# Four-layer network with adaptive norms, FFNs, retention, pooling and attention mixers

A Trainium2 kernel in Tile, and a series of changes to it. Each change is traced through the code, then its result is given.

The kernel runs twelve sub-layers over 320 token columns (256 of a prompt, 64 of a sample), with the residual `self.x` and its scaled parts `xh` and `xl` kept in SBUF. Weights stream in chunks of eight 128×128 tiles through `raw` (six slots), are split into a rounded part and a remainder in `split` (four slots each), and `mm3` forms a product with them as three matmuls into PSUM. `sub_tiles` fixes the order of the weight tiles, and each sub-layer's loop must take them in that same order. From v = 2 on, the adaptive vectors `modv` are computed in steps that `ada_plan` spreads over the chunks, on VectorE (`"d"`) or on TensorE through the single PSUM slot of `adap` (`"a"`). Work between the projections is queued by tick with `at`, and data dependencies and slots order the engines.

## The inputs

The reference program's inputs, by name, type and shape:

~~~text
x_prompt: float32 [1, 256, 1024]
x_sample: float32 [1, 64, 1024]
c_prompt: float32 [1, 1024]
c_sample: float32 [1, 1024]
state_ret: float32 [2, 1, 4, 256, 512]
state_pool: float32 [1, 1, 15, 1024]
cache_att_k: float32 [1, 1, 256, 16, 64]
cache_att_v: float32 [1, 1, 256, 16, 64]
norm_g: float32 [4, 3, 1024]
ada_w: float32 [4, 1024, 9216]
ada_b: float32 [4, 9216]
ffn1_w_in: float32 [4, 1024, 5632]
ffn1_w_out: float32 [4, 2816, 1024]
ffn2_w_in: float32 [4, 1024, 5632]
ffn2_w_out: float32 [4, 2816, 1024]
ret_w_in: float32 [2, 1024, 6144]
ret_w_out: float32 [2, 2048, 1024]
ret_gn_g: float32 [2, 4, 512]
pool_w: float32 [1, 4, 256, 256]
pool_b: float32 [1, 1024]
pool_scale: float32 [1, 1024]
att_w_qkv: float32 [1, 1024, 3072]
att_w_o: float32 [1, 1024, 1024]
att_q_g: float32 [1, 64]
att_k_g: float32 [1, 64]
att_rel_bias: float32 [1, 16, 320]
~~~

## The kernel

This version passes the check below. Parts that the changes do not touch are left out, as marked.

~~~python
import heapq
from collections import deque
from contextlib import ExitStack
import numpy as np
import concourse.bass as bass
import concourse.tile as tile
from concourse import mybir
from concourse._compat import with_exitstack
F32 = mybir.dt.float32
F32R = mybir.dt.float32r
I32 = mybir.dt.int32
AF = mybir.ActivationFunctionType
ALU = mybir.AluOpType
AX = mybir.AxisListType
PSUM = bass.MemoryType.PSUM
P = 128
D = 1024
KT = D // P
NP_, NS = 256, 64
NT = NP_ + NS
SEQS = ((0, NP_), (NP_, NT))
TOKT = ((0, 128), (128, 256), (256, 320))
FULLT = ((0, 128), (128, 256), (192, 320))
NB = NT + 2
NPOOL = NB + 16
XW, TW = 352, 336
DEPTH = 4
DFF = 2816
FT = DFF // P
EPS = 1e-6
RH, RDK, RDV = 4, 256, 512
WINDOWS = (2, 4, 8, 16)
NBUF = 15
NPAIR = 8
HD = 64
REL_MIN, REL_MAX = -63, 256
NEG = -1e30
GAMMA = [1.0 - 2.0 ** (-5.0 - h) for h in range(RH)]
SUBS = []
for _i in range(DEPTH):
    SUBS += [("ffn1", _i), (("ret", "pool", "att")[_i % 3], _i), ("ffn2", _i)]
PE_STEP = 1
ROOM_IN = {"ffn": 0.72, "poo": 0.0, "att": 0.0}
ROOM_NORM = 0.23
ROOM_OUT = {"ffn": 0.6, "ret": 0.5, "poo": 0.0, "att": 0.0}
ROOM_RET = (1, 0, 0, 0, 0, 0, 0, 0, 0, 1, 2, 0)
AHEAD = 3
NRAW, NTWIN, NWIDE = 6, 24, 2
NSPLIT = AHEAD + 1
NORMED_FROM, NORMED_STEP = 8, 2
STAT_AT, SPREAD_AT = 5, 8
RET_DELAYS = (7, 8, 8, 4, 5, 8, 13, 2, 18, 14, 2, 20)
ATT_DELAYS = (3, 6, 8, 10, 12, 13, 14, 15)
ATT_GAP, V_DELAY = 3, 5
SHIFT_AT = 5
RET_EARLY, ATT_EARLY = (9,), (4,)
ATT_LATE = 5
JOINT = tuple((m, kt, h) for kt in range(6) for m, h in ((0, (0, 1)), (1, (0, 1)), (2, (0,))))
JOINT += tuple((m, kt, h) for m, h in ((0, (0, 1)), (1, (0, 1)), (2, (0,))) for kt in (6, 7))
JOINT += tuple((2, kt, (1,)) for kt in range(KT))
def sub_tiles(kind, layer):
    j = layer // 3
    out = []
    if kind in ("ffn1", "ffn2"):
        wi, wo = kind + "_w_in", kind + "_w_out"
        joint = kind == "ffn2" and layer % 3 == 1
        steps = tuple((m, kt, (0, 1)) for m in range(3 if joint else 0, FT) for kt in range(KT))
        for m, kt, halves in (JOINT if joint else ()) + steps:
            out += [(wi, layer, kt, i * DFF + m * P) for i in halves]
        for m in range(KT):
            for kt in range(FT):
                out.append((wo, layer, kt, m * P))
    elif kind == "ret":
        for h in range(RH):
            for base, n, w in ((0, 2, RDK), (D, 2, RDK), (2 * D, 4, RDV), (4 * D, 4, RDV)):
                for m in range(n):
                    for kt in range(KT):
                        out.append(("ret_w_in", j, kt, base + h * w + m * P))
        out += [("ret_w_out", j, kt, m * P) for m, kt in out_order(4 * RH, RET_EARLY)]
    elif kind == "pool":
        for g in range(4):
            for kt in range(2):
                for m in range(2):
                    out.append(("pool_w", (j, g), kt, m * P))
    else:
        for hp, part in att_columns():
            for base in ((0, D), (2 * D,))[part]:
                for kt in range(KT):
                    out.append(("att_w_qkv", j, kt, base + hp * P))
        out += [("att_w_o", j, kt, m * P) for m, kt in out_order(NPAIR, ATT_EARLY)]
    return out
def out_order(nk, early):
    cuts = (0, *early, nk)
    out = [(m, kt) for a, b in zip(cuts, cuts[1:]) for m in range(5) for kt in range(a, b)]
    return out + [(m, kt) for m in range(5, KT) for kt in range(nk)]
def att_columns():
    out = [(0, 0), (1, 0), (0, 1), (1, 1)]
    for hp in range(2, NPAIR):
        out += [(hp, 0)] if hp >= ATT_LATE else [(hp, 0), (hp, 1)]
    return out + [(hp, 1) for hp in range(ATT_LATE, NPAIR)]
def chunk_starts(subs):
    starts, n = [], 0
    for kind, layer in subs:
        starts.append(n)
        n += len(sub_tiles(kind, layer)) // 8
    return starts, n
def ada_plan(subs):
    starts, total = chunk_starts(subs)
    due, room = {}, [0.0] * total
    for n, (kind, layer) in enumerate(subs):
        w_in = {"ffn1": 44, "ffn2": 44, "ret": 48, "att": 24, "pool": 0}[kind]
        size = len(sub_tiles(kind, layer)) // 8
        due[3 * n + 2] = starts[n] + w_in
        if n + 1 < len(subs):
            ahead = 3 if kind in ("ffn1", "ffn2") else (size - w_in) * (KT - SHIFT_AT) // KT
            due[3 * n + 3] = starts[n] + max(w_in, size - ahead)
            due[3 * n + 4] = starts[n] + w_in
        for c in range(size):
            if 3 <= c < size - 2:
                own = ROOM_IN if c < w_in else ROOM_OUT
                room[starts[n] + c] = ROOM_RET[c % 12] if kind == "ret" and c < w_in else own[kind[:3]]
                if kind[:3] == "ffn" and c < 2 * NORMED_FROM:
                    joint = n and subs[n - 1][0] == "pool"
                    room[starts[n] + c] = 0.0 if n == 0 and c < 6 else 0.05 if joint else ROOM_NORM
    order = sorted(due, key=lambda v: (due[v], v))
    got = np.concatenate([[0.0], np.cumsum(room)])
    plan = {}
    on_pe, done = [], 0
    for v in order:
        if got[due[v] - 2] >= done + KT:
            for t in range(KT):
                done += 1
                c = max(1, int(np.searchsorted(got, done - 1e-6)) - 1)
                plan.setdefault(c, []).append(("d", v, t))
        else:
            on_pe.append(v)
    at = 1.0
    for i, v in enumerate(on_pe):
        rest = min((due[u] - 2 - at) / (KT / PE_STEP * (k + 1)) for k, u in enumerate(on_pe[i:]))
        for kt in range(0, KT, PE_STEP):
            plan.setdefault(int(at), []).append(("a", v, kt))
            at += max(0.0, rest)
    return plan
def ada_layout(subs):
    return {v: what for todo in ada_plan(subs).values() for what, v, _ in todo} | {0: "a", 1: "a"}
class Consts:
    def __init__(self):
        self.at, self.parts, self.n = {}, [], 0
    def add(self, name, a):
        a = np.asarray(a, np.float32).reshape(P, -1)
        self.at[name] = (self.n, self.n + a.shape[1])
        self.parts.append(a)
        self.n += a.shape[1]
def constants():
# ... lines 155 to 197 left out
CONSTS, TABLES = constants(), tables()
class Stream:
    def __init__(self, k, subs):
        self.k, self.nc = k, k.nc
        self.plan = ada_plan(subs)
# ... lines 203 to 218 left out
    def load(self):
        if self.next_load >= len(self.units):
            return
        u = self.units[self.next_load]
        self.next_load += 1
        t = self.k.raw.tile([P, 1024], F32, tag="raw", name="raw")
        src = self.k.wmain[u[1]] if u[0] == "m" else self.k.wada[u[1], u[2]]
        self.nc.sync.dma_start(out=t, in_=src)
        self.loaded.append((u, t))
    def take(self, u):
        got, t = self.loaded.popleft()
        assert got == u, (got, u)
        return t
    def split_hi(self, c):
        if c < self.total:
            t = self.take(("m", c))
            hi = self.k.split.tile([P, 1024], F32R, tag="hi", name="hi")
            self.nc.scalar.activation(out=hi, in_=t, func=AF.Copy)
            self.split_t[c] = [hi, t]
    def split_lo(self, c):
        if c < self.total:
            hi, t = self.split_t[c]
            lo = self.k.split.tile([P, 1024], F32R, tag="lo", name="lo")
            self.nc.vector.tensor_tensor(out=lo, in0=t, in1=hi.bitcast(F32), op=ALU.subtract)
            self.load()
            self.split_t[c][1] = lo
    def next_tile(self):
        return self.next_tiles(1)
# ... lines 247 to 266 left out
class Kernel:
    def __init__(self, ctx, tc, a, subs):
        self.tc, self.nc, self.a = tc, tc.nc, a
        self.subs = subs
        self.wmain, self.wada = a["wmain"], a["wada"]
        self.now, self.queued, self.queue = 0, 0, []
        self.rx_at = 0
        self.unfinished = self.hid = None
        one = self.one = ctx.enter_context(tc.tile_pool(name="one", bufs=1))
        self.raw = ctx.enter_context(tc.tile_pool(name="raw", bufs=NRAW))
        self.split = ctx.enter_context(tc.tile_pool(name="split", bufs=NSPLIT))
        self.mod = ctx.enter_context(tc.tile_pool(name="mod", bufs=4))
        self.small = ctx.enter_context(tc.tile_pool(name="small", bufs=2))
        self.twin = ctx.enter_context(tc.tile_pool(name="twin", bufs=NTWIN))
        self.wide = ctx.enter_context(tc.tile_pool(name="wide", bufs=NWIDE))
        self.mm = ctx.enter_context(tc.tile_pool(name="mm", bufs=2, space=PSUM))
        self.wk = ctx.enter_context(tc.tile_pool(name="wk", bufs=3, space=PSUM))
        self.adap = ctx.enter_context(tc.tile_pool(name="adap", bufs=1, space=PSUM))
        def load(name, shape):
            t = one.tile(shape, F32, tag=name, name=name)
            self.nc.sync.dma_start(out=t, in_=a[name])
            return t
        nc = self.nc
        self.ct = load("ct", [P, KT, 2])
        self.stream = Stream(self, subs)
        self.x = load("xt", [P, KT, NT])
        self.norm_g = load("norm_gt", [P, 3 * DEPTH, KT, 1])
        self.ada_b = load("ada_bt", [P, 9 * DEPTH, KT, 1])
        cst = load("cst", [P, CONSTS.n])
        one.tile([P, 8], F32, tag="line", name="line")
        self.ident, self.blk, self.ones = cst[:, 0:P], cst[:, P:P + 2], cst[:, P + 2:P + 3]
        self.own, self.rest = cst[:, P + 3:P + 4], cst[:, P + 4:P + 5]
        def load_late():
            self.cb = load("cb", [P, 2, D])
            self.at(10, lambda: nc.scalar.activation(out=self.cb, in_=self.cb, func=AF.Silu))
            tab = load("tab", [P, TABLES.n])
            self.vecs = load("vecs", [P, 52])
            def const(name, *dims):
                lo, hi = TABLES.at[name]
                ap = tab[:, lo:hi]
                return ap.rearrange("p (a b) -> p a b", b=dims[1]) if dims else ap
            self.cos, self.sin = const("cos"), const("sin")
            self.dec, self.kdec = const("dec", RH, 256), const("kdec", RH, 3)
            self.qdec = const("qdec", RH, NS)
        self.load_late = load_late
        self.junk = one.tile([P, D], F32, tag="junk", name="junk")
        self.xh = one.tile([P, KT, XW], F32R, tag="xh", name="xh")
        self.xl = one.tile([P, KT, XW], F32R, tag="xl", name="xl")
        self.rx = one.tile([P, NPOOL], F32, tag="rx", name="rx")
        self.acc = one.tile([P, 384], F32, tag="acc", name="acc")
        self.cpad = one.tile([P, KT, 32], F32, tag="cpad", name="cpad")
# ... lines 318 to 322 left out
    def mm3(self, out, hi, lo, xh, xl, start, stop):
        t = self.nc.tensor
        t.matmul(out=out, lhsT=hi, rhs=xh, start=start, stop=False)
        t.matmul(out=out, lhsT=hi, rhs=xl, start=False, stop=False)
        t.matmul(out=out, lhsT=lo, rhs=xh, start=False, stop=stop)
    def keep_going(self, n):
        ps = self.wk.tile([P, 512], F32, tag="wk", name="idle")
        for _ in range(n):
            self.nc.tensor.matmul(out=ps[:, 0:NT], lhsT=self.xh[:, 0, 0:P], rhs=self.xl[:, 0, 0:NT], start=True, stop=True)
    def banks(self):
        return self.mm.tile([P, 2, 512], F32, tag="mm", name="mm")
    def pair(self):
        t = self.banks()
        return t[:, 0], t[:, 1], t
    def bank(self):
        return self.banks()[:, 0]
    def four_banks(self):
        t = (self.banks(), self.banks())
        return [t[i % 2][:, i // 2] for i in range(4)]
    def spare_bank(self):
        return self.adap.tile([P, 512], F32, tag="ada", name="spare")
    def twins(self, name, dt=F32, n=2):
        return self.twin.tile([P, n, TW], dt, tag="twin", name=name)
    def single(self, name):
        return self.wide.tile([P, NT], F32, tag="wide", name=name)
    def parts(self, src):
        t = self.twins("part", F32R)
        hi, lo = t[:, 0, 0:NT], t[:, 1, 0:NT]
        self.nc.scalar.activation(out=hi, in_=src, func=AF.Copy)
        self.nc.vector.tensor_tensor(out=lo, in0=src, in1=hi.bitcast(F32), op=ALU.subtract)
        return hi, lo
    def parts_later(self, src, done):
        t = self.twins("part", F32R)
        hi, lo = t[:, 0, 0:NT], t[:, 1, 0:NT]
        self.nc.scalar.activation(out=hi, in_=src, func=AF.Copy)
        def rest():
            self.nc.vector.tensor_tensor(out=lo, in0=src, in1=hi.bitcast(F32), op=ALU.subtract)
            done((hi, lo))
        self.at(1, rest)
    def rsqrt(self, m, n):
        v = self.nc.vector
        y = self.small.tile([P, n], F32, tag=f"y{n}", name="y")
        hm = self.small.tile([P, n], F32, tag=f"hm{n}", name="hm")
        t = self.small.tile([P, n], F32, tag=f"nt{n}", name="nt")
# ... lines 367 to 374 left out
    def at(self, delay, f):
        self.queued += 1
        heapq.heappush(self.queue, (self.now + delay, self.queued, f))
    def after_norm(self, delay, f):
        self.at(max(delay, self.rx_at - self.now), f)
    def tick(self):
        self.now += 1
        while self.queue and self.queue[0][0] <= self.now:
            heapq.heappop(self.queue)[2]()
    def flush(self):
        while self.queue:
            heapq.heappop(self.queue)[2]()
    def ada_pe(self, v, kts):
        nc = self.nc
        for kt in kts:
            if kt == 0:
                self.ada_ps = self.adap.tile([P, 512], F32, tag="ada", name="ada")[:, 0:256]
            t = self.stream.take(("a", v, kt))
            for j in range(4):
                nc.tensor.matmul(out=self.ada_ps[32 * j:32 * j + 32, :], lhsT=self.cpad[:, kt, :],
                                 rhs=t[:, 256 * j:256 * j + 256], start=kt == 0, stop=kt == KT - 1)
            self.stream.load()
        if kts[-1] == KT - 1:
            tr = self.small.tile([P, KT, 32], F32, tag="adat", name="adat", bufs=1)
            nc.vector.transpose(out=tr.rearrange("p t s -> p (t s)"), in_=self.ada_ps)
            o = self.mod.tile([P, KT, 2], F32, tag=f"mod{v % 3}", name="mod")
            self.ada_end(v, o, tr[:, :, 0:2])
    def ada_dve(self, v, i):
        nc = self.nc
        if i == 0:
            self.modv[v] = self.mod.tile([P, KT, 2], F32, tag=f"mod{v % 3}", name="mod")
# ... lines 406 to 424 left out
    def operand_hi(self, n, t):
        g = self.modv[3 * n + 1]
        for s, (b, e) in enumerate(SEQS):
            self.nc.scalar.activation(out=self.xh[:, t, b:e], in_=self.x[:, t, b:e], func=AF.Copy,
                                      scale=g[:, t, s:s + 1])
    def operand_lo(self, n, t):
        g = self.modv[3 * n + 1]
        for s, (b, e) in enumerate(SEQS):
            self.nc.vector.scalar_tensor_tensor(
                out=self.xl[:, t, b:e], in0=self.x[:, t, b:e], scalar=g[:, t, s:s + 1],
                in1=self.xh[:, t, b:e].bitcast(F32), op0=ALU.mult, op1=ALU.subtract)
    def square(self, t):
        sq = self.acc if t == 0 else self.single("sq")
        self.nc.scalar.activation(out=sq[:, 0:NT], in_=self.x[:, t, :], func=AF.Square)
        return sq
    def add_square(self, t, sq):
        if t:
            self.nc.vector.tensor_tensor(out=self.acc[:, 0:NT], in0=self.acc[:, 0:NT], in1=sq[:, 0:NT], op=ALU.add)
    def shift_columns(self, n):
        nc = self.nc
        b = self.modv[3 * n]
        nc.scalar.activation(out=self.xh[:, :, NT:NB], in_=b, func=AF.Copy)
        nc.vector.tensor_tensor(out=self.xl[:, :, NT:NB], in0=b, in1=self.xh[:, :, NT:NB].bitcast(F32), op=ALU.subtract)
    def rstd(self, cols):
        ps = self.wk.tile([P, 512], F32, tag="wk", name="stat")
        for k, (b, e) in enumerate(cols):
            self.nc.tensor.matmul(out=ps[:, k:k + 1], lhsT=self.acc[:, b:e], rhs=self.ones, start=True, stop=True)
        m = self.small.tile([P, 3], F32, tag="m3", name="m3")
        self.nc.vector.tensor_scalar(out=m, in0=ps[:, 0:3], scalar1=1.0 / D, scalar2=EPS, op0=ALU.mult, op1=ALU.add)
        return self.rsqrt(m, 3)
    def begin(self, stat_at=STAT_AT, spread_at=SPREAD_AT):
        nc = self.nc
        st = {}
        def stat():
            st["y"] = self.rstd(tuple((P * k, P * k + P) for k in range(3)))
        def spread():
            y = st["y"]
            ps = self.wk.tile([P, 512], F32, tag="wk", name="rps")
            for k, (b, e) in enumerate(TOKT):
                nc.tensor.matmul(out=ps[:, b:e], lhsT=y[:, k:k + 1].to_broadcast([P, P]), rhs=self.ident[:, 0:e - b],
                                 start=True, stop=True)
            nc.vector.tensor_copy(out=self.rx[:, 0:NT], in_=ps[:, 0:NT])
        self.at(stat_at, stat)
        self.at(spread_at, spread)
        self.rx_at = self.now + spread_at
    def residual(self, n, m, ps, gain=None):
        nc = self.nc
        g = self.modv[3 * n + 2] if gain is None else gain
        for s, (b, e) in enumerate(SEQS):
            nc.vector.scalar_tensor_tensor(out=self.x[:, m, b:e], in0=ps[:, b:e], scalar=g[:, m, s:s + 1],
                                           in1=self.x[:, m, b:e], op0=ALU.mult, op1=ALU.add)
        self.finish_operand()
        self.after_residual(n, m)
    def after_residual(self, n, m):
        if n + 1 == len(self.subs):
            self.nc.scalar.dma_start(out=self.a["yt"][:, m], in_=self.x[:, m])
            return
        self.operand_hi(n + 1, m)
        sq = self.square(m)
        def rest():
            self.operand_lo(n + 1, m)
            self.add_square(m, sq)
        self.unfinished = rest
        if m == KT - 1:
            self.finish_operand()
        else:
            self.at(1, self.finish_operand)
    def finish_operand(self):
        f, self.unfinished = self.unfinished, None
        if f is not None:
            f()
    def project(self, ps, ncol=NB):
        for kt in range(KT):
            hi, lo = self.stream.next_tile()
            self.mm3(ps[:, 0:ncol], hi, lo, self.xh[:, kt, 0:ncol], self.xl[:, kt, 0:ncol], kt == 0, kt == KT - 1)
    def normed(self, ps):
        n = ps.shape[1]
        t = self.twins("twin", n=n)
        self.nc.vector.tensor_tensor(out=t[:, :, 0:NB], in0=ps[:, :, 0:NB],
                                     in1=self.rx[:, None, 0:NB].to_broadcast([P, n, NB]), op=ALU.mult)
        return [t[:, i] for i in range(n)]
    def shifted(self, t, func=AF.Identity):
        for s, (b, e) in enumerate(SEQS):
            self.nc.scalar.activation(out=t[:, b:e], in_=t[:, b:e], func=func, bias=t[:, NT + s:NT + s + 1])
        return t
    def normed_operand(self, n, nh, nl):
        nc = self.nc
        g, b = self.modv[3 * n + 1], self.modv[3 * n]
        def high(kt):
            u = self.single("normed")
            nc.vector.tensor_tensor(out=u, in0=self.x[:, kt], in1=self.rx[:, 0:NT], op=ALU.mult)
            for s, (c0, c1) in enumerate(SEQS):
                nc.scalar.activation(out=u[:, c0:c1], in_=u[:, c0:c1], func=AF.Identity, scale=g[:, kt, s:s + 1],
                                     bias=b[:, kt, s:s + 1])
            nc.scalar.activation(out=nh[:, kt], in_=u, func=AF.Copy)
            self.at(NORMED_STEP, lambda: nc.vector.tensor_tensor(out=nl[:, kt], in0=u, in1=nh[:, kt].bitcast(F32),
                                                                 op=ALU.subtract))
        for kt in range(KT):
            self.after_norm(self.rx_at - self.now + 3 + NORMED_STEP * kt, lambda kt=kt: high(kt))
    def ffn_evac(self, ps, hid, normed=False):
        nc = self.nc
        def combine(g, u, out):
            nc.vector.tensor_tensor(out=out, in0=u, in1=g, op=ALU.mult)
            self.parts_later(out, hid.append)
        if normed:
            t = self.twins("twin")
            g, u = t[:, 0, 0:NT], t[:, 1, 0:NT]
            nc.scalar.activation(out=g, in_=ps[0][:, 0:NT], func=AF.Silu)
            self.at(1, lambda: combine(g, ps[1][:, 0:NT], u))
            return
        if ps[2] is not None:
            g, u = self.normed(ps[2])
        else:
            t = self.twins("twin")
            g, u = t[:, 0], t[:, 1]
            for z, b in zip((g, u), ps):
                nc.vector.tensor_tensor(out=z[:, 0:NB], in0=b[:, 0:NB], in1=self.rx[:, 0:NB], op=ALU.mult)
        self.shifted(g, AF.Silu)
        self.shifted(u)
        self.at(2, lambda: combine(g[:, 0:NT], u[:, 0:NT], u[:, 0:NT]))
    def ffn_step(self, ps, kt, halves=(0, 1), operand=None):
        xh, xl = (t[:, kt] for t in operand or (self.xh[:, :, 0:NB], self.xl[:, :, 0:NB]))
        for i in halves:
            hi, lo = self.stream.next_tile()
            self.mm3(ps[i][:, 0:xh.shape[1]], hi, lo, xh, xl, kt == 0, kt == KT - 1)
    def ffn_joint(self, before):
        hid = self.hid = []
        self.begin(9, 11)
        ps = [self.pair(), self.pair(), [self.spare_bank(), None, None]]
        for m, kt, halves in JOINT:
            if m == 0:
                for f in before.get(kt, ()):
                    f()
            if halves == (1,) and kt == 0:
                ps[m][1] = self.wk.tile([P, 512], F32, tag="wk", name="half")
            self.ffn_step(ps[m], kt, halves)
            if kt == KT - 1 and 1 in halves:
                self.after_norm(1, lambda m=m: self.ffn_evac(ps[m], hid))
    def ffn(self, n):
        with self.tc.tile_pool(name=f"ffn{n}", bufs=1) as fp:
            self.ffn_in(fp, n)
            self.ffn_out(n)
    def ffn_in(self, fp, n):
# ... lines 568 to 572 left out
        operand = [fp.tile([P, KT, NT], F32R, tag=name, name=name) for name in ("nh", "nl")]
# ... lines 574 to 597 left out
    def retention(self, n, layer):
        nc, a, j = self.nc, self.a, layer // 3
        with self.tc.tile_pool(name=f"ret{n}", bufs=2) as rp:
            y1 = [None] * (4 * RH)
            self.begin()
            for h in range(RH):
                self.retention_head(rp, j, h, y1)
            self.out_projection(n, 4 * RH, RET_EARLY, y1)
    def retention_head(self, rp, j, h, y1):
        nc, a = self.nc, self.a
        q, k, v, g, o, on = [], [], [], [], [], []
        vt = rp.tile([P, 3, RDV], F32, tag="vt", name="vt", bufs=1)
        kd = rp.tile([P, 3, RDK], F32, tag="kd", name="kd", bufs=1)
        sd = rp.tile([P, 448 + 2 * NS], F32, tag="sd", name="sd", bufs=1)
        mv = self.small.tile([P, 3, 2], F32, tag="mv", name="mv")
        def wk():
            return self.wk.tile([P, 512], F32, tag="wk", name="wk")
        def linear(ps, dst):
            dst += [self.shifted(t) for t in self.normed(ps)]
        def gated(ps):
            g.extend(self.shifted(t, AF.Silu) for t in self.normed(ps))
        def rotate(z):
# ... lines 620 to 629 left out
            z[:] = [r0, r1]
        def halves(t):
            return ((0, P, 0),) if t < 2 else ((NS, P, NS), (NS, P, 0))
        def k_rows(ts):
            ps = wk()
            for i, t in enumerate(ts):
# ... lines 636 to 643 left out
        def v_rows(t):
            b, e = FULLT[t]
            ps = wk()
            for i in range(4):
                nc.tensor.transpose(out=ps[:, P * i:P * i + P], in_=v[i][:, b:e], identity=self.ident)
            for b, e, o in halves(t):
                nc.scalar.activation(out=vt[o:o + e - b, t, :], in_=ps[b:e, :], func=AF.Copy)
# ... lines 651 to 664 left out
        def attend(t):
            ps = wk()
            pairs = (((sd[:, 0:128], vt[:, 0]),), ((sd[:, 128:256], vt[:, 0]), (sd[:, 256:384], vt[:, 1])),
                     ((sd[:, 384:512], s0[:, 0]), (sd[:, 448:576], s0[:, 1]), (sd[:, 320:448], vt[:, 2])))[t]
            for i, (w, x) in enumerate(pairs):
                nc.tensor.matmul(out=ps, lhsT=w, rhs=x, start=i == 0, stop=i == len(pairs) - 1)
            o.append(ps)
            st = self.small.tile([P, 6], F32, tag="bn", name="bn")
            nc.vector.bn_stats(out=st, in_=ps)
            nc.vector.bn_aggr(out=mv[:, t, :], in_=st)
        def group_norm():
            m = self.small.tile([P, 3], F32, tag="gnm", name="gnm")
            nc.vector.tensor_scalar(out=m, in0=mv[:, :, 1], scalar1=EPS, scalar2=None, op0=ALU.add)
            y = self.rsqrt(m, 3)
            nb = self.small.tile([P, 3], F32, tag="gnb", name="gnb")
            nc.vector.scalar_tensor_tensor(out=nb, in0=mv[:, :, 0], scalar=-1.0, in1=y, op0=ALU.mult, op1=ALU.mult)
            for t in range(3):
                u = rp.tile([P, RDV], F32, tag="on", name="on", bufs=3)
# ... lines 683 to 694 left out
        def state_prompt(d):
            ps = wk()
            for t in range(2):
                nc.tensor.matmul(out=ps, lhsT=kd[:, t, P * d:P * d + P], rhs=vt[:, t], start=t == 0, stop=t == 1)
            st = rp.tile([P, RDV], F32, tag="st", name="st", bufs=2)
            nc.scalar.activation(out=st, in_=ps, func=AF.Copy)
            nc.gpsimd.dma_start(out=a["ret_p"][j, h, d], in_=st)
        def state_sample():
# ... lines 703 to 706 left out
            def store(d):
                st = rp.tile([P, RDV], F32, tag="st", name="st", bufs=2)
                nc.vector.scalar_tensor_tensor(out=st, in0=s0[:, d], scalar=float(GAMMA[h] ** 64), in1=ps[d],
                                               op0=ALU.mult, op1=ALU.add)
                nc.gpsimd.dma_start(out=a["ret_s"][j, h, d], in_=st)
            store(0)
            self.at(1, lambda: store(1))
        def columns(f):
            ps = self.banks()
            for i in range(2):
                self.project(ps[:, i])
            self.after_norm(1, lambda: f(ps))
        s0 = None
        def load_state():
            nonlocal s0
            s0 = rp.tile([P, 2, RDV], F32, tag="s0", name="s0", bufs=1)
            (nc.gpsimd if h else nc.sync).dma_start(out=s0, in_=a["s0"][j, h])
        self.at(12, load_state)
        for z in (q, k):
            columns(lambda ps, z=z: linear(ps, z))
            self.after_norm(1, lambda z=z: rotate(z))
        self.at(RET_DELAYS[0], lambda: k_rows((0, 1)))
        self.at(RET_DELAYS[1], scores)
        self.at(RET_DELAYS[2], lambda: k_rows((2,)))
        for _ in range(2):
            columns(lambda ps: linear(ps, v))
        for t in range(3):
            self.at(RET_DELAYS[3] + t, lambda t=t: v_rows(t))
            self.at(RET_DELAYS[4] + t, lambda t=t: attend(t))
        self.at(RET_DELAYS[5], group_norm)
        last = h == RH - 1
        for i in range(4):
            self.at(RET_DELAYS[6] + (1 if last else RET_DELAYS[7]) * i, lambda i=i: gate(i))
        for d in range(2):
            self.at(RET_DELAYS[8] + d if last else RET_DELAYS[9] + RET_DELAYS[10] * d, lambda d=d: state_prompt(d))
        self.at(RET_DELAYS[11], state_sample)
        for _ in range(2):
            columns(gated)
    def out_projection(self, n, nk, early, operands):
        ps = dict(enumerate((*self.four_banks(), self.spare_bank())))
        for i, (m, kt) in enumerate(out_order(nk, early)):
            hi, lo = self.stream.next_tile()
            if m == SHIFT_AT and kt == 0 and n + 1 < len(self.subs):
                self.shift_columns(n + 1)
            if operands[kt] is None:
                self.flush()
            if kt == 0 and m >= 5:
                ps[m] = self.bank()
            h, l = operands[kt]
            self.mm3(ps[m][:, 0:NT], hi, lo, h, l, kt == 0, kt == nk - 1)
            if kt == nk - 1:
                self.residual(n, m, ps[m])
    def old_rows(self):
        nc = self.nc
        buf = self.single("buf")[:, 0:KT * 16].rearrange("p (a b) -> p a b", b=16)
        nc.gpsimd.dma_start(out=buf, in_=self.a["buf"])
        def split():
            nc.scalar.activation(out=self.xh[:, :, NB:NPOOL], in_=buf, func=AF.Copy)
            nc.vector.tensor_tensor(out=self.xl[:, :, NB:NPOOL], in0=buf,
                                    in1=self.xh[:, :, NB:NPOOL].bitcast(F32), op=ALU.subtract)
        self.at(3, split)
    def pooling(self, n, layer):
# ... lines 769 to 771 left out
        with self.tc.tile_pool(name=f"pool{n}", bufs=1) as pp:
            def one(name, shape):
                return pp.tile(shape, F32, tag=name, name=name)
            g, b = self.modv[3 * n + 1], self.modv[3 * n]
            win = one("win", [P, 4, 448])
            nc.gpsimd.dma_start(out=win, in_=a["win"])
            gain, add = one("gain", [P, KT, 2]), one("add", [P, KT, 2])
            rows = one("rows", [P, KT, 2, NBUF])
            for s, (_, e) in enumerate(SEQS):
                v.tensor_tensor(out=gain[:, :, s], in0=self.modv[3 * n + 2][:, :, s], in1=self.vecs[:, 40:48],
                                op=ALU.mult)
                v.tensor_tensor(out=add[:, :, s], in0=gain[:, :, s], in1=self.vecs[:, 32:40], op=ALU.mult)
# ... lines 784 to 787 left out
            for q in range(2):
                ps[2, q] = self.wk.tile([P, 512], F32, tag="wk", name="pm")
# ... lines 790 to 804 left out
            for t in range(3):
                nc.scalar.activation(out=u[t][:, 0:512], in_=ps[t, 0], func=AF.Copy, scale=y[:, t:t + 1])
            for t in range(3):
                v.tensor_scalar(out=u[t][:, 512:D], in0=ps[t, 1], scalar1=y[:, t:t + 1], scalar2=None, op0=ALU.mult)
            if n + 1 < len(self.subs):
                self.shift_columns(n + 1)
            def mix(m):
                po = self.wk.tile([P, 512], F32, tag="wk", name="pw")
                for t, (w0, w1, b0, b1) in enumerate(((0, 256, 0, 256), (256, 384, 128, 256), (384, 448, 256, 320))):
                    nc.tensor.matmul(out=po[:, b0:b1], lhsT=u[t][:, P * m:P * m + P], rhs=win[:, m // 2, w0:w1],
                                     start=t != 1, stop=t != 0)
                self.residual(n, m, po, gain)
            cuts = (0, 3, 5, 7, KT)
            self.ffn_joint({kt: [lambda m=m: mix(m) for m in range(b, e)]
                            for kt, (b, e) in enumerate(zip(cuts, cuts[1:]))})
            rp = self.wk.tile([P, 512], F32, tag="wk", name="rps")
            for t, (c0, c1) in enumerate(TOKT):
                o = c0 - cols[t][0]
                nc.tensor.matmul(out=rp[:, c0:c1], lhsT=y[:, t:t + 1].to_broadcast([P, P]),
                                 rhs=self.ident[:, o:o + c1 - c0], start=True, stop=True)
            full = [P, KT, NBUF]
# ... lines 826 to 831 left out
    def attention(self, n, layer):
        nc, a = self.nc, self.a
        with self.tc.tile_pool(name=f"att{n}", bufs=2) as ap:
            o1 = [None] * NPAIR
            self.chain = 0
            self.begin()
            pairs = [self.attention_pair(ap, hp, o1) for hp in range(NPAIR)]
            for hp, part in att_columns():
                pairs[hp][part]()
            self.out_projection(n, NPAIR, ATT_EARLY, o1)
    def attention_pair(self, ap, hp, o1):
        nc, a = self.nc, self.a
        ts = nc.vector.tensor_scalar
        fb, fs, ck, cv, vt, pr, pt = (None,) * 7
        z = {}
        def start():
            nonlocal fb, fs, ck, cv, vt, pr, pt
            fb = ap.tile([P, 2, 384], F32, tag="fb", name="fb")
            nc.gpsimd.dma_start(out=fb, in_=a["fb"][:, hp])
            nc.gpsimd.memset(fb[0:64, :, 320:384], NEG)
            fs = ap.tile([P, 384], F32, tag="fs", name="fs")
# ... lines 853 to 855 left out
            ck = ap.tile([P, NP_], F32, tag="ck", name="ck")
            nc.gpsimd.dma_start(out=ck, in_=a["ckt"][:, hp])
            vt = ap.tile([P, 3, P], F32, tag="vt", name="vt")
            pr = ap.tile([P, 1152], F32, tag="pr", name="pr")
            pt = [pr[:, 384 * e:384 * e + 384] for e in range(3)]
        def old_values():
            nonlocal cv
            cv = ap.tile([P, 2, P], F32, tag="cv", name="cv")
            nc.gpsimd.dma_start(out=cv, in_=a["cv"][:, :, P * hp:P * hp + P])
        def wk():
            return self.wk.tile([P, 512], F32, tag="wk", name="wk")
        def linear(ps, names):
            sq = self.twins("sq") if names == "qk" else None
            for i, (t, name) in enumerate(zip(self.normed(ps), names)):
                z[name] = self.shifted(t)[:, 0:NT]
                if name == "v":
                    nc.gpsimd.dma_start(out=a["v_o"][hp], in_=z[name])
                else:
                    z[name + "2"] = sq[:, i]
                    nc.scalar.activation(out=z[name + "2"][:, 0:NT], in_=z[name], func=AF.Square)
        def stats():
# ... lines 877 to 883 left out
            m = self.small.tile([P, 12], F32, tag="m12", name="m12")
            ts(out=m, in0=ps[:, 0:12], scalar1=1.0 / HD, scalar2=EPS, op0=ALU.mult, op1=ALU.add)
            y = z["y"] = self.rsqrt(m, 12)
            rq = z["rq"] = self.small.tile([P, 6], F32, tag="rq", name="rq")
            ts(out=rq, in0=y[:, 0:6], scalar1=HD ** -0.5, scalar2=None, op0=ALU.mult)
        def v_rows():
            ps = wk()
            for t, (b, e) in enumerate(FULLT):
                nc.tensor.transpose(out=ps[:, P * t:P * t + P], in_=z["v"][:, b:e], identity=self.ident)
            nc.scalar.activation(out=vt.rearrange("p a b -> p (a b)"), in_=ps[:, 0:384], func=AF.Copy)
            meet()
        def keys():
# ... lines 896 to 903 left out
            nc.vector.scalar_tensor_tensor(out=kn, in0=z["k"], scalar=self.vecs[:, 49:50], in1=ps[:, 0:NT],
                                           op0=ALU.mult, op1=ALU.mult)
            ts(out=kq, in0=kn, scalar1=self.vecs[:, 48:49], scalar2=None, op0=ALU.mult)
            nc.gpsimd.dma_start(out=a["k_o"][hp], in_=kn)
            z["kq"] = kq
            ts(out=ck, in0=ck, scalar1=self.vecs[:, 48:49], scalar2=None, op0=ALU.mult)
        def softmax(parts):
            n = len(parts)
            nm = self.small.tile([P, n], F32, tag=f"nm{n}", name="nm")
            sm = self.small.tile([P, n], F32, tag=f"sm{n}", name="sm")
            for i, p in enumerate(parts):
                nc.vector.tensor_reduce(out=nm[:, i:i + 1], in_=p, axis=AX.X, op=ALU.max, negate=True)
                nc.scalar.activation(out=p, in_=p, func=AF.Exp, bias=nm[:, i:i + 1], accum_out=sm[:, i:i + 1])
            def divide():
                nc.vector.reciprocal(out=sm, in_=sm)
                for i, p in enumerate(parts):
                    ts(out=p, in0=p, scalar1=sm[:, i:i + 1], scalar2=None, op0=ALU.mult)
            self.at(1, divide)
        def scored(out, ps, rq, bias):
            nc.vector.scalar_tensor_tensor(out=out, in0=ps, scalar=rq, in1=bias, op0=ALU.mult, op1=ALU.add)
        def prompt_scores():
            q, k = z["q"], z["kq"]
            parts = []
            both = [wk(), wk()]
            for b, f in ((0, 128), (128, 384)):
                for e, ps in enumerate(both):
                    r = slice(64 * e, 64 * e + 64)
                    nc.tensor.matmul(out=ps[:, b:f], lhsT=q[r, b:b + 128], rhs=k[r, 0:f - b], start=True, stop=True)
            for e, ps in enumerate(both):
                for t, (b, f) in enumerate(((0, 128), (128, 384))):
                    p = pr[:, 384 * e + b:384 * e + f]
                    scored(p, ps[:, b:f], z["rq"][:, 2 * t + e:2 * t + e + 1], fb[:, e, 384 - (f - b):384])
                    parts.append(p)
            softmax(parts)
        def sample_scores():
            ps = wk()
# ... lines 940 to 949 left out
        def turn(e):
            ps = wk()
            for i in range(3):
                c = 384 * e + P * i
                nc.tensor.transpose(out=ps[:, P * i:P * i + P], in_=pr[:, c:c + P], identity=self.ident)
            nc.scalar.activation(out=pt[e], in_=ps[:, 0:384], func=AF.Copy)
# ... lines 956 to 971 left out
        def meet():
            z["met"] = z.get("met", 0) + 1
            if z["met"] == 2:
                self.at(1, values)
        def columns(names):
            ps = self.banks()[:, 0:len(names)]
            for i in range(len(names)):
                self.project(ps[:, i])
            self.after_norm(1, lambda: linear(ps, names))
        def first():
            start()
            columns("qk")
            self.chain = max(self.now, self.rx_at - 1, self.chain + ATT_GAP)
            turns = [lambda e=e: turn(e) for e in range(3)]
            steps = (stats, keys, prompt_scores, sample_scores, *turns, meet)
            self.at(self.chain - self.now + 6, old_values)
            for delay, f in zip(ATT_DELAYS, steps):
                self.at(self.chain - self.now + delay, f)
        def second():
            columns("v")
            self.at(V_DELAY, v_rows)
        return first, second
def build(ctx, tc, a, subs=SUBS):
    k = Kernel(ctx, tc, a, subs)
    nc = k.nc
    nc.scalar.activation(out=k.cpad[:, :, 0:2], in_=k.ct, func=AF.Silu)
    for t in range(KT):
        k.add_square(t, k.square(t))
    k.ada_pe(1, range(KT))
    for t in range(KT):
        k.operand_hi(0, t)
        k.operand_lo(0, t)
    k.ada_pe(0, range(0, 6))
    k.stream.split_hi(0)
    k.stream.split_lo(0)
    k.keep_going(12)
    k.ada_pe(0, range(6, 7))
    k.keep_going(4)
    k.ada_pe(0, range(7, 8))
    k.keep_going(5)
    k.shift_columns(0)
    for c in range(1, AHEAD):
        k.stream.split_hi(c)
        k.stream.split_lo(c)
    k.load_late()
    for n, (kind, layer) in enumerate(subs):
        if kind in ("ffn1", "ffn2"):
            k.ffn(n)
        elif kind == "ret":
            k.retention(n, layer)
        elif kind == "pool":
            k.pooling(n, layer)
        else:
            k.attention(n, layer)
@with_exitstack
def kernel_body(ctx, tc, a, subs=SUBS):
    with tc.manual_schedule():
        build(ctx, tc, a, subs)
def feature_major(v, n):
    return np.ascontiguousarray(np.asarray(v).reshape(n, KT, P).transpose(2, 0, 1))
def lay_out(inputs, subs=SUBS):
    i = {k: np.asarray(v) for k, v in inputs.items()}
    f = np.float32
    tiles = [t for kind, layer in subs for t in sub_tiles(kind, layer)]
    wmain = np.empty((len(tiles) // 8, P, 8, P), f)
    for n, (w, j, kt, col) in enumerate(tiles):
        wmain[n // 8, :, n % 8] = i[w][j][kt * P:(kt + 1) * P, col:col + P]
# ... lines 1039 to 1055 left out
    vecs = np.concatenate([
# ... lines 1057 to 1059 left out
        np.tile(qg, 2)[:, None], np.tile(kg, 2)[:, None], np.tile(qg, 2)[:, None], np.tile(kg, 2)[:, None],
# ... lines 1061 to 1079 left out
OUTS = {
# ... lines 1081 to 1087 left out
def kernel(**inputs):
# ... lines 1089 to 1092 left out
    for name, v in lay_out(inputs).items():
        v = np.ascontiguousarray(v, dtype=np.float32)
        arrays[f"in_{name}"] = v
        a[name] = nc.dram_tensor(f"in_{name}", v.shape, F32, kind="ExternalInput").ap()
    for name, shape in OUTS.items():
        a[name] = nc.dram_tensor(f"out_{name}", shape, F32, kind="ExternalOutput").ap()
# ... lines 1099 to 1112 left out
~~~

## The check

Each version is built for the chip and then run in the instruction-level simulator with its race detector on. The run must end, and the outputs must be finite and agree with the reference within bounds. A version can fail by a data race (a PSUM bank conflict among them), a semaphore race, a deadlock, NaN or inf, wrong values, a read of memory that it has not written, or a refusal by the build. The simulator fills memory that was never written with NaN and refuses most reads of bytes that still belong to an earlier tile. Tile gives a tile its slot at its first write; tiles of one tag take their slots in the order in which the code first writes them, while other ready work may be reordered; a deadlock over slots is found when the kernel is built.

## Change 1, to the kernel above

~~~diff
--- before.py
+++ after.py
@@ -63,10 +63,10 @@
     out = []
     if kind in ("ffn1", "ffn2"):
         wi, wo = kind + "_w_in", kind + "_w_out"
-        joint = kind == "ffn2" and layer % 3 == 1
-        steps = tuple((m, kt, (0, 1)) for m in range(3 if joint else 0, FT) for kt in range(KT))
-        for m, kt, halves in (JOINT if joint else ()) + steps:
-            out += [(wi, layer, kt, i * DFF + m * P) for i in halves]
+        for m in range(FT):
+            for kt in range(KT):
+                out.append((wi, layer, kt, m * P))
+                out.append((wi, layer, kt, DFF + m * P))
         for m in range(KT):
             for kt in range(FT):
                 out.append((wo, layer, kt, m * P))
@@ -91,8 +91,8 @@
     return out
 def out_order(nk, early):
     cuts = (0, *early, nk)
-    out = [(m, kt) for a, b in zip(cuts, cuts[1:]) for m in range(5) for kt in range(a, b)]
-    return out + [(m, kt) for m in range(5, KT) for kt in range(nk)]
+    out = [(m, kt) for a, b in zip(cuts, cuts[1:]) for m in range(4) for kt in range(a, b)]
+    return out + [(m, kt) for m in range(4, KT) for kt in range(nk)]
 def att_columns():
     out = [(0, 0), (1, 0), (0, 1), (1, 1)]
     for hp in range(2, NPAIR):
@@ -109,12 +109,11 @@
     due, room = {}, [0.0] * total
     for n, (kind, layer) in enumerate(subs):
         w_in = {"ffn1": 44, "ffn2": 44, "ret": 48, "att": 24, "pool": 0}[kind]
-        size = len(sub_tiles(kind, layer)) // 8
         due[3 * n + 2] = starts[n] + w_in
         if n + 1 < len(subs):
-            ahead = 3 if kind in ("ffn1", "ffn2") else (size - w_in) * (KT - SHIFT_AT) // KT
-            due[3 * n + 3] = starts[n] + max(w_in, size - ahead)
+            due[3 * n + 3] = starts[n] + w_in
             due[3 * n + 4] = starts[n] + w_in
+        size = len(sub_tiles(kind, layer)) // 8
         for c in range(size):
             if 3 <= c < size - 2:
                 own = ROOM_IN if c < w_in else ROOM_OUT
~~~

The change lists ffn weights in one plain order, cuts the interleaved part of `out_order` from five output tiles to four, and sets an earlier due point for `3 * n + 3`. Two things are to be checked: whether `sub_tiles` lists tiles in the order `ffn_joint` consumes them, and whether the single `adap` slot is free when `out_projection` first writes `ps[4]`.

`ffn_joint` walks `JOINT` and takes one tile per half: first five tiles at kt = 0, namely both halves of m = 0, both of m = 1 and the first of m = 2. `sub_tiles` now lists layer 1's `ffn2` plainly, so its first five tiles are m = 0 at kt = 0 (two), kt = 1 (two) and kt = 2 (one). The third tile is therefore multiplied by `xh[:, 0]` into m = 1's bank, although it holds m = 0's rows for kt = 1. `lay_out` follows `sub_tiles`, and `take` compares only unit names, so nothing stops this. Both orders hold 48 tiles for m = 0 to 2, so m = 3 is aligned again, but three of the 22 hidden tiles are wrong.

In `ada_plan`, v = 4 now needs 24 and `got[42]` is 21.02, so it goes to `on_pe`. Its eight steps fall at chunks 1, 6, 11, 16, 21, 26, 31 and 36. The first `out_projection` starts at chunk 114, so the `adap` slot is free there.

The wrong hidden tiles enter `self.x` through layer 1's second ffn and carry into `yt`.

Verdict: it gives wrong values.

Result: the version gave wrong values.

~~~text
output 0 (1, 256, 1024): relative error 4.045e-02 (under 2e-2 is asked for); farthest at (0, 0, 75): -1.4761872291564941 for 8.711774826049805
output 1 (1, 64, 1024): relative error 2.571e-02 (under 2e-2 is asked for); farthest at (0, 29, 178): 6.184523582458496 for 6.9537529945373535
output 2 (2, 1, 4, 256, 512): relative error 1.551e-02 (under 2e-2 is asked for); farthest at (1, 0, 3, 231, 492): -4.4096832275390625 for -4.271768569946289
output 3 (2, 1, 4, 256, 512): relative error 1.656e-02 (under 2e-2 is asked for); farthest at (1, 0, 3, 183, 249): -2.012932538986206 for -1.9318809509277344
output 4 (1, 1, 15, 1024): relative error 1.434e-06 (under 2e-2 is asked for); farthest at (0, 0, 14, 159): 5.305888652801514 for 5.305909156799316
[cut]
~~~

## Change 2, to the kernel above

~~~diff
--- before.py
+++ after.py
@@ -40,9 +40,9 @@
 for _i in range(DEPTH):
     SUBS += [("ffn1", _i), (("ret", "pool", "att")[_i % 3], _i), ("ffn2", _i)]
 PE_STEP = 1
-ROOM_IN = {"ffn": 0.72, "poo": 0.0, "att": 0.0}
-ROOM_NORM = 0.23
-ROOM_OUT = {"ffn": 0.6, "ret": 0.5, "poo": 0.0, "att": 0.0}
+ROOM_IN = {"ffn": 0.70, "poo": 0.0, "att": 0.0}
+ROOM_NORM = 0.2
+ROOM_OUT = {"ffn": 0.6, "ret": 0.5, "poo": 0.0, "att": 0.3}
 ROOM_RET = (1, 0, 0, 0, 0, 0, 0, 0, 0, 1, 2, 0)
 AHEAD = 3
 NRAW, NTWIN, NWIDE = 6, 24, 2
@@ -52,7 +52,6 @@
 RET_DELAYS = (7, 8, 8, 4, 5, 8, 13, 2, 18, 14, 2, 20)
 ATT_DELAYS = (3, 6, 8, 10, 12, 13, 14, 15)
 ATT_GAP, V_DELAY = 3, 5
-SHIFT_AT = 5
 RET_EARLY, ATT_EARLY = (9,), (4,)
 ATT_LATE = 5
 JOINT = tuple((m, kt, h) for kt in range(6) for m, h in ((0, (0, 1)), (1, (0, 1)), (2, (0,))))
@@ -91,8 +90,8 @@
     return out
 def out_order(nk, early):
     cuts = (0, *early, nk)
-    out = [(m, kt) for a, b in zip(cuts, cuts[1:]) for m in range(5) for kt in range(a, b)]
-    return out + [(m, kt) for m in range(5, KT) for kt in range(nk)]
+    out = [(m, kt) for a, b in zip(cuts, cuts[1:]) for m in range(4) for kt in range(a, b)]
+    return out + [(m, kt) for m in range(4, KT) for kt in range(nk)]
 def att_columns():
     out = [(0, 0), (1, 0), (0, 1), (1, 1)]
     for hp in range(2, NPAIR):
@@ -112,16 +111,14 @@
         size = len(sub_tiles(kind, layer)) // 8
         due[3 * n + 2] = starts[n] + w_in
         if n + 1 < len(subs):
-            ahead = 3 if kind in ("ffn1", "ffn2") else (size - w_in) * (KT - SHIFT_AT) // KT
-            due[3 * n + 3] = starts[n] + max(w_in, size - ahead)
+            due[3 * n + 3] = starts[n] + max(w_in, size - 3)
             due[3 * n + 4] = starts[n] + w_in
         for c in range(size):
             if 3 <= c < size - 2:
                 own = ROOM_IN if c < w_in else ROOM_OUT
                 room[starts[n] + c] = ROOM_RET[c % 12] if kind == "ret" and c < w_in else own[kind[:3]]
                 if kind[:3] == "ffn" and c < 2 * NORMED_FROM:
-                    joint = n and subs[n - 1][0] == "pool"
-                    room[starts[n] + c] = 0.0 if n == 0 and c < 6 else 0.05 if joint else ROOM_NORM
+                    room[starts[n] + c] = ROOM_NORM
     order = sorted(due, key=lambda v: (due[v], v))
     got = np.concatenate([[0.0], np.cumsum(room)])
     plan = {}
@@ -298,7 +295,7 @@
         self.own, self.rest = cst[:, P + 3:P + 4], cst[:, P + 4:P + 5]
         def load_late():
             self.cb = load("cb", [P, 2, D])
-            self.at(10, lambda: nc.scalar.activation(out=self.cb, in_=self.cb, func=AF.Silu))
+            self.at(6, lambda: nc.scalar.activation(out=self.cb, in_=self.cb, func=AF.Silu))
             tab = load("tab", [P, TABLES.n])
             self.vecs = load("vecs", [P, 52])
             def const(name, *dims):
@@ -469,11 +466,15 @@
         self.rx_at = self.now + spread_at
     def residual(self, n, m, ps, gain=None):
         nc = self.nc
+        pooled = gain is not None
+        if not pooled:
+            self.finish_operand()
         g = self.modv[3 * n + 2] if gain is None else gain
         for s, (b, e) in enumerate(SEQS):
             nc.vector.scalar_tensor_tensor(out=self.x[:, m, b:e], in0=ps[:, b:e], scalar=g[:, m, s:s + 1],
                                            in1=self.x[:, m, b:e], op0=ALU.mult, op1=ALU.add)
-        self.finish_operand()
+        if pooled:
+            self.finish_operand()
         self.after_residual(n, m)
     def after_residual(self, n, m):
         if n + 1 == len(self.subs):
@@ -517,8 +518,8 @@
                 nc.scalar.activation(out=u[:, c0:c1], in_=u[:, c0:c1], func=AF.Identity, scale=g[:, kt, s:s + 1],
                                      bias=b[:, kt, s:s + 1])
             nc.scalar.activation(out=nh[:, kt], in_=u, func=AF.Copy)
-            self.at(NORMED_STEP, lambda: nc.vector.tensor_tensor(out=nl[:, kt], in0=u, in1=nh[:, kt].bitcast(F32),
-                                                                 op=ALU.subtract))
+            self.at(1, lambda: nc.vector.tensor_tensor(out=nl[:, kt], in0=u, in1=nh[:, kt].bitcast(F32),
+                                                       op=ALU.subtract))
         for kt in range(KT):
             self.after_norm(self.rx_at - self.now + 3 + NORMED_STEP * kt, lambda kt=kt: high(kt))
     def ffn_evac(self, ps, hid, normed=False):
@@ -743,15 +744,15 @@
         for _ in range(2):
             columns(gated)
     def out_projection(self, n, nk, early, operands):
-        ps = dict(enumerate((*self.four_banks(), self.spare_bank())))
+        ps = dict(enumerate(self.four_banks()))
         for i, (m, kt) in enumerate(out_order(nk, early)):
             hi, lo = self.stream.next_tile()
-            if m == SHIFT_AT and kt == 0 and n + 1 < len(self.subs):
+            if m == KT - 1 and kt == 0 and n + 1 < len(self.subs):
                 self.shift_columns(n + 1)
             if operands[kt] is None:
                 self.flush()
-            if kt == 0 and m >= 5:
-                ps[m] = self.bank()
+            if kt == 0 and m >= 4:
+                ps[m] = self.spare_bank() if m == 4 else self.bank()
             h, l = operands[kt]
             self.mm3(ps[m][:, 0:NT], hi, lo, h, l, kt == 0, kt == nk - 1)
             if kt == nk - 1:
~~~

The change retunes the ada room and delays, interleaves four output tiles, takes `spare_bank` at `m == 4`, shifts columns at the last tile, and finishes operands before unpooled residuals. Two things are to be checked: whether the `Silu` on `self.cb` is issued before the first `ada_dve` step reads it, and whether no `ada_pe` accumulation is open in `adap` while `ps[4]` is in use.

`self.now` is 0 when `load_late` queues the `Silu`, and plan chunks count consumed weights from the first ffn. In the kernel, room 0.23 from chunk 6 gives `got[11]` = 1.15, so the first `ada_dve` step is planned at chunk 10, against a delay of 10. Now 0.2 from chunk 3 gives `got[8]` = 1.0: chunk 7, against a delay of 6. The kernel passes, so its ticks reach 10 by chunk 10; counted evenly from 0 they then reach 6 by chunk 7, and the `Silu` is issued first.

With the new rooms an ffn gives 34.2, retention 22 and attention 1.8. The tightest tests are v = 16, 124.6 against 120, and v = 24, 193.9 against 192. All 34 vectors pass, `on_pe` is empty, and `ada_pe` runs only in `build`, where v = 1 and v = 0 both reach kt = 7. No accumulation is open when `ps[4]` takes `adap`.

`shift_columns` at m = 7 falls at chunk 62 of retention and 31 of attention, after due points 61 and 29. `finish_operand` still runs before `after_residual` replaces `self.unfinished`.

Verdict: it passes the check.

Result: the version passed the check.

## Change 3, to the kernel above

~~~diff
--- before.py
+++ after.py
@@ -121,7 +121,7 @@
                 room[starts[n] + c] = ROOM_RET[c % 12] if kind == "ret" and c < w_in else own[kind[:3]]
                 if kind[:3] == "ffn" and c < 2 * NORMED_FROM:
                     joint = n and subs[n - 1][0] == "pool"
-                    room[starts[n] + c] = 0.0 if n == 0 and c < 6 else 0.05 if joint else ROOM_NORM
+                    room[starts[n] + c] = 0.0 if c < 6 or joint else ROOM_NORM
     order = sorted(due, key=lambda v: (due[v], v))
     got = np.concatenate([[0.0], np.cumsum(room)])
     plan = {}
~~~

The change gives zero ada room to the first six chunks of every ffn, and to all of the early chunks of an ffn that follows pooling. Two things are to be checked: whether any vector moved to `on_pe` keeps its `ada_ps` accumulation clear of the `spare_bank` uses of `adap`, and whether every `modv` entry is complete before its first reader.

In `ada_plan`, 23 vectors pass before v = 24, so it needs `got[423]` >= 192. The rooms before it are four ffns at 34.46, one at 32.16 and a retention at 22: 192.00 in decimals. `np.cumsum` adds doubles, and carrying the roundings through leaves the sum 23·2^-45 below 192. So v = 24 goes to `on_pe` with a spacing of 422/8 = 52.75. Its steps fall at chunks 1, 53, 106, 159, 212, 264, 317 and 370, and its `ada` tile keeps the only `adap` slot until the transpose after chunk 370.

Retention's `out_projection` starts at chunk 114 and first writes `ps[4]` at its tile 36, in chunk 118. That matmul waits for the slot. Four chunks then keep all four `hi` slots, the six `raw` slots stay full, and step four at chunk 159 is never reached.

`modv[24]`, planned complete by chunk 370 against its due point 425, would precede its reader. The circle closes first: deadlock.

Verdict: it deadlocks.

Result: the version deadlocked.

~~~text
DeadlockException: Deadlock detected!
Tile spare_5118 (needed by I-5313, InstMatmult from kernel.py::325) is waiting for a slot of tag 'ada' of pool 'adap' (bufs=1); all of that tag's slots are held by ada_369.
Tile hi_5325 (needed by I-5326, InstActivation from kernel.py::236) is waiting for a slot of tag 'hi' (without tag= or offset=, a tile's tag is its name) of pool 'split' (bufs=4); all of that tag's slots are held by hi_5155, hi_5189, hi_5237, hi_5289.
Tile raw_5347 (needed by I-5348, InstDMACopy from kernel.py::226) is waiting for a slot of tag 'raw' (without tag= or offset=, a tile's tag is its name) of pool 'raw' (bufs=6); all of that tag's slots are held by raw_5171, raw_5175, raw_5214, raw_5262, raw_5275, raw_5305.
[cut]
~~~
